# A change to a kernel

A Trainium2 kernel in raw Bass. Each change is traced through the code before it is run; then its result is given, and at the end why.

## The inputs

From the reference program:

~~~python
D_MODEL = 1024
BATCH = 1
SEQ = 512
DEPTH = 2
DEC_BATCH = 8
DEC_SEQ = 4
PAST_LEN = 1024
PAGE_SIZE = 128
N_BRANCH = 4
D_BR = D_MODEL // N_BRANCH
HEAD_DIM = 64
N_HEADS = D_BR // HEAD_DIM
CONV_W = 3
POOL_WINDOWS = (2, 4, 8, 16)
POOL_GROUP = D_BR // len(POOL_WINDOWS)
POOL_CTX = max(POOL_WINDOWS) - 1
RANK_W = D_MODEL // 16
RANK_A = D_MODEL // 16
RANK_G = D_MODEL // 8
D_CONV_IN = 3 * D_BR
D_RWKV_IN = 3 * D_BR + RANK_W + RANK_A + RANK_G
D_POOL_IN = D_BR
D_SB_IN = 3 * D_BR
D_IN = D_CONV_IN + D_RWKV_IN + D_POOL_IN + D_SB_IN
IN_SPLITS = (D_CONV_IN, D_CONV_IN + D_RWKV_IN, D_CONV_IN + D_RWKV_IN + D_POOL_IN)
RWKV_SPLITS = (D_BR, 2 * D_BR, 3 * D_BR, 3 * D_BR + RANK_W, 3 * D_BR + RANK_W + RANK_A)
D_FF = ((8 * D_MODEL // 3 + 127) // 128) * 128
N_MOD = 9
SB_BLOCK = 128
SB_BIAS_INIT = -8.0
EPS = 1e-6
LNX_EPS = 64e-5
kernel_name = 'hybrid_conv_rwkv7_pool_stickbreak_step'
~~~

The reference program's inputs, by name, type and shape:

~~~text
x_prompt: float32 [1, 512, 1024]
x_sample: float32 [8, 4, 1024]
c_prompt: float32 [1, 1024]
c_sample: float32 [8, 1024]
cache_k: float32 [2, 80, 128, 4, 64]
cache_v: float32 [2, 80, 128, 4, 64]
page_table: int32 [8, 8]
state_conv: float32 [2, 8, 2, 256]
state_shift: float32 [2, 8, 1024]
state_wkv: float32 [2, 8, 4, 64, 64]
state_pool: float32 [2, 8, 15, 256]
ada_w: float32 [2, 1024, 9216]
ada_b: float32 [2, 9216]
norm_g: float32 [2, 3, 1024]
w_ffn_up: float32 [2, 2, 1024, 5632]
w_ffn_down: float32 [2, 2, 2816, 1024]
w_in: float32 [2, 1024, 2816]
conv_w: float32 [2, 3, 256]
rwkv_mu: float32 [2, 1024]
rwkv_w0: float32 [2, 256]
rwkv_w2: float32 [2, 64, 256]
rwkv_a0: float32 [2, 256]
rwkv_a2: float32 [2, 64, 256]
rwkv_g2: float32 [2, 128, 256]
rwkv_k_k: float32 [2, 256]
rwkv_k_a: float32 [2, 256]
rwkv_r_k: float32 [2, 256]
rwkv_lnx_g: float32 [2, 256]
rwkv_lnx_b: float32 [2, 256]
pool_w: float32 [2, 4, 64, 64]
pool_scale: float32 [2, 256]
q_norm_g: float32 [2, 64]
k_norm_g: float32 [2, 64]
sb_bias: float32 [2, 4]
w_gate: float32 [2, 4, 1024, 1024]
w_branch: float32 [2, 4, 256, 1024]
w_out: float32 [2, 1024, 1024]
~~~

## The kernel

This version passes the check below. Parts that the changes do not touch are left out, as marked.

~~~python
from contextlib import ExitStack
import numpy as np
import concourse.bass as bass
from concourse import mybir
F32 = mybir.dt.float32
I32 = mybir.dt.int32
ALU = mybir.AluOpType
ACT = mybir.ActivationFunctionType
P = 128
D_MODEL, DEPTH = 1024, 2
KT = D_MODEL // P
TP, NSEQ, TD = 512, 8, 4
TS = NSEQ * TD
T = TP + TS
HALF = T // 2
# ... lines 16 to 21 left out
NIN = D_IN // P
# ... lines 23 to 89 left out
            "M3": (10, 14)}[name][q]
UP_ACT = {"copy": (1, 2), "gate1": (3, 5), "gate2": (4, 6)}
UP_DVE = {"U2": (1, 6), "U3": (2, 8), "third": (3, 9), "c21": (4, 10), "c12": (5, 11), "hid": (7, 12)}
SEG = {0: (0, 0, 512), 1: (1, 0, 384), 2: (2, 0, 256), 3: (1, 384, 128)}
OFF = {kt: 512 * b + c for kt, (b, c, _) in SEG.items()}
BRANCH_ORDER = (2, 0, 3, 1)
BRANCH_ROWS = (4, 0, 6)
FILLS = 48
SPLIT = (2, 10)
PLAIN_FILLS = FILLS - 4 * (SPLIT[1] - SPLIT[0])
# ... lines 100 to 107 stand in the diff
    return f if f < 4 * SPLIT[0] else f - 4 * (SPLIT[1] - SPLIT[0])
ADA_FIRST, ADA_UP = 8, 28
CHUNK = 4
assert ADA_FIRST + ADA_UP == 9 * CHUNK
PAIRS = 10
SINGLE = FT - 2 * PAIRS
QUARTER = HALF // 2
HID_ROOM = (8, 9, 10, 11, 12, 13, 14, 4, 5, 6, 7, 0, 1, 2, 3)
MOD_ORDER = (0, 1, 2, 3, 4, 6, 7, 5, 8)
def chunk_of(l, f, r):
# ... lines 118 to 121 left out
    before = [(a, b, c) for a in range(DEPTH) for b in range(2) for c in range(1, PAIRS + 1)
              if (a, b, c) < (l, f, r) and chunk_of(a, b, c) is not None]
# ... lines 124 to 127 left out
    before = [1 for a in range(DEPTH) for b in range(3) if (a, b) < (l, n) and norm_chunk(a, b) is not None]
# ... lines 129 to 175 left out
def last_part(l, stage, n):
    if stage == "in":
        k = 4 * n + 4
    elif stage == "gate":
# ... lines 180 to 185 left out
    def __init__(self, sem, per_layer, credit=0, unit=1):
        self.sem, self.per_layer, self.credit, self.unit = sem, per_layer, credit, unit
    def upto(self, layer, n):
        return layer * (self.per_layer * self.unit) + (n * self.unit + self.credit)
def build(nc, xT, cT, cst_d, lp_d, pages_d, w_ada, w_up, w_down, w_in, w_gate, w_branch, w_out,
          cache_d, x_kept, o_y, o_k, o_v, o_conv, o_shift, o_wkv, o_pool):
    ctx = ExitStack()
    with ctx:
# ... lines 194 to 199 left out
        proj = sb("proj", [P, NIN, T])
# ... lines 201 to 211 left out
        hid, merged = proj, proj
# ... lines 213 to 284 left out
        r_, k_, v_ = y[:, 2:4, :], proj[:, 16:18, :], proj[:, 18:20, :]
        xt2 = proj[:, 20:22, :]
        kkv, bv = proj[:, 8:10, :], proj[:, 10:12, :]
        gg, bon = proj[:, 12:14, :], proj[:, 14:16, :]
# ... lines 289 to 307 left out
        rtail = sb("rtail", [P, 3 * 256 + 4 + 16])
        sat = rtail[:, 0:256]
        sbd = rtail[:, 256:512].rearrange("p (f n) -> p f n", f=2)
        stmp = rtail[:, 512:768].rearrange("p (f n) -> p f n", f=2)
        pend = rtail[:, 768:772].rearrange("p (f n) -> p f n", f=2)
        pends = rtail[:, 772:788].rearrange("p (f n) -> p f n", f=2)
# ... lines 314 to 322 left out
        side_rooms = (side, proj[:, 14:18, :].rearrange("p a n -> p (a n)")[:, 0:PANEL])
        def front_room(i):
            if i < 2:
                return ws[:, PANEL * i:PANEL * i + PANEL]
            v = y[:, 0:4, :] if i == 7 else proj[:, 4 * i - 8:4 * i - 4, :]
            return v.rearrange("p a n -> p (a n)")[:, 0:PANEL]
        def mod_room(n, k):
# ... lines 330 to 332 left out
            return proj[:, a:a + 4, :].rearrange("p a n -> p (a n)")[:, 0:PANEL]
# ... lines 334 to 342 left out
        pair_gate1, pair_gate2 = gt[:, 0, :], gt[:, 1, :]
        gate1, gate2 = gt[:, 0, 0:HALF], gt[:, 0, HALF:T]
        c12, c21 = gt[:, 1, 0:HALF], gt[:, 1, HALF:T]
        in_first, in_second, in_third = last_inner[:, :], masked_room[:, 544:544 + HALF], rtail[:, 512:512 + HALF]
        ps = ctx.enter_context(nc.psum_tensor("ps", [P, 8, 512], F32))
        ahead = ws[:, 1024:2048].rearrange("p (s k m) -> p s k m", s=2, k=4)
        def ahead_sum(i):
            return ahead[:, i] if i < 2 else wsum1[:, i]
        def up_act(engine, l, f, q, name):
            engine.wait_ge(wi_act.sem, wi_act.upto(l, 6 * f + UP_ACT[name][q]))
        def up_dve(engine, l, f, q, name):
# ... lines 354 to 359 stand in the diff
            if i == 2:
                return (tsum[:, t, 0:2, QUARTER:HALF] if t else u[:, 4:6, QUARTER:HALF])
            if t == 0:
                v = stage_out[:, 0:HALF] if i == 3 else rtail[:, HALF * i:HALF * i + HALF]
                return v.rearrange("p (k n) -> p k n", k=2)
            n = 3 * (t - 1) + (0, 1, None, 2)[i]
            v = proj[:, 20 + n // 2, HALF * (n % 2):HALF * (n % 2) + HALF] if n < 4 else \
                u[:, n - 4, HALF:T] if n < 8 else last_inner[:, :]
            return v.rearrange("p (k n) -> p k n", k=2)
        def hid_sum(c, i, k):
            if c == 0 and (i, k) == (3, 3):
# ... lines 371 to 375 left out
            return hid_sums[2][:, 4 * (0, 2, 3, 1)[i] + k, :]
        def split_tok(i, k):
            return mix_tok[:, i, k, :]
        def split_sums(l, g):
            gate, room = (load_number(l, "gate", 2 * g + i) % R for i in range(2))
            a21 = ring[:, gate, 0:4 * 256].rearrange("p (k m) -> p k m", k=4)[:, :, P:256]
            s1, s2, s4 = (ring[:, room, 512 * i:512 * i + 512].rearrange("p (k m) -> p k m", k=4) for i in (1, 2, 3))
            return s1, s2, a21, s4
        def in_out(j, c, hf):
            return proj[:, 2 * IN_ORDER[j] + c, hf * HALF:hf * HALF + HALF]
# ... lines 386 to 392 stand in the diff
            w = ring[:, load_number(l, "in", j) % R, :].rearrange("p (k m) -> p k m", k=KT)
            return w[:, 0:4, 0:P], w[:, 4:8, 0:P], w[:, 0:4, P:256], w[:, 4:8, P:256]
        def in_products(engine, l, j, n):
            engine.wait_ge(is_pe.sem, is_pe.upto(l, 6 * IN_SPLIT.index(j) + n))
        def in_weights(engine, l, j, n):
            engine.wait_ge(is_weights.sem, is_weights.upto(l, 3 * IN_SPLIT.index(j) + n))
        def in_act(engine, l, j, name):
            engine.wait_ge(is_act.sem, is_act.upto(l, len(IN_ACT) * IN_SPLIT.index(j) + IN_ACT[name]))
        def in_dve(engine, l, j, name):
            engine.wait_ge(is_dve.sem, is_dve.upto(l, len(IN_DVE) * IN_SPLIT.index(j) + IN_DVE[name]))
# ... lines 403 to 506 left out
        in_done = signal("proj_halves", 44)
# ... lines 508 to 512 left out
        is_weights = signal("in_weight_sums", 3 * len(IN_SPLIT))
        is_last = signal("in_last_weight_sums", len(IN_SPLIT))
        is_pe = signal("in_products", 6 * len(IN_SPLIT))
        is_act = signal("in_scalar", len(IN_ACT) * len(IN_SPLIT))
        is_dve = signal("in_vector", len(IN_DVE) * len(IN_SPLIT))
# ... lines 518 to 535 left out
        vt_act = signal("v_tokens", 1)
# ... lines 537 to 674 left out
        def _(pool):
            pool.dma_start(pages[:, :], pages_d).then_inc(pages_loaded.sem, 16)
            pool.wait_ge(pages_loaded.sem, 16)
            for l in range(DEPTH):
# ... lines 679 to 686 left out
                def block_sums(stage, place, unit, n):
# ... lines 688 to 692 left out
                    elif stage in ("down0", "down1") and place == 1:
                        pair_pe(pool, l, int(stage[-1]), PAIRS, "4.3")
                    elif l or unit >= 2:
# ... lines 696 to 715 left out
                def first_ahead_sums(f):
# ... lines 717 to 719 left out
                    elif l:
# ... lines 721 to 818 left out
                    pool.wait_ge(x_saved.sem, x_saved.upto(l, 1))
                    pool.wait_ge(up_done.sem, up_done.upto(l, U0[1] + 16))
                    pool.wait_ge(us_done.sem, us_done.upto(l, 2))
                    nc.gpsimd.tensor_tensor(mix_tok[:, 0], b12, b11, ALU.subtract).then_inc(sp_sums.sem, 1)
                    pool.wait_ge(sp_sums.sem, sp_sums.upto(l, 1))
                    nc.gpsimd.tensor_tensor(mix_tok[:, 1], b22, mix_tok[:, 0], ALU.subtract).then_inc(sp_sums.sem, 1)
                    pool.wait_ge(sp_sums.sem, sp_sums.upto(l, 2))
                    nc.gpsimd.tensor_tensor(mix_tok[:, 3], b21, mix_tok[:, 1], ALU.subtract).then_inc(sp_sums.sem, 1)
                    nc.gpsimd.tensor_tensor(mix_tok[:, 2], b22, b12, ALU.subtract).then_inc(sp_sums.sem, 1)
                def in_weight_sums(j):
                    panel_wait(pool, l, "in", j)
# ... lines 830 to 836 stand in the diff
                        in_products(pool, l, 9, 5)
                    nc.gpsimd.tensor_tensor(s1, a21, a22, ALU.add).then_inc(is_weights.sem, 1)
                    in_weights(pool, l, j, 1)
                    nc.gpsimd.tensor_tensor(s2, s1, a11, ALU.subtract).then_inc(is_weights.sem, 1)
                    nc.gpsimd.tensor_tensor(a21, a11, a21, ALU.subtract).then_inc(is_weights.sem, 1)
                def in_last_weight_sum(j):
                    a11, a12, a21, a22 = in_blocks(l, j)
                    in_products(pool, l, j, 3)
                    in_weights(pool, l, j, 2)
                    nc.gpsimd.tensor_tensor(a12, a12, in_rooms(j)[1], ALU.subtract).then_inc(is_last.sem, 1)
                def split_weight_sums(g):
# ... lines 848 to 855 left out
                    done = 4 * (g - SPLIT[0])
                    nc.gpsimd.tensor_tensor(s1, a21, a22, ALU.add).then_inc(sp_weights.sem, 1)
                    pool.wait_ge(sp_weights.sem, sp_weights.upto(l, done + 1))
                    nc.gpsimd.tensor_tensor(s2, s1, a11, ALU.subtract).then_inc(sp_weights.sem, 1)
                    nc.gpsimd.tensor_tensor(s3, a11, a21, ALU.subtract).then_inc(sp_weights.sem, 1)
                    pool.wait_ge(sp_weights.sem, sp_weights.upto(l, done + 2))
                    nc.gpsimd.tensor_tensor(s4, a12, s2, ALU.subtract).then_inc(sp_weights.sem, 1)
                weight_sums(0)
                pool.wait_ge(x_done.sem, x_done.upto(l, 8))
                in_weight_sums(1)
                mix_token_sums()
# ... lines 867 to 873 stand in the diff
                        pool.dma_start(to[a:a + HD, :, :], proj[HD - a:P - a, at:at + 2, 0:TP])\
                            .then_inc(qk_turned.sem, 16)
                cache_loads(4, 16)
                in_weight_sums(7)
                in_weight_sums(8)
                cache_loads(16, 20)
                in_weight_sums(9)
                cache_loads(20, 24)
                in_last_weight_sum(7)
                cache_loads(24, 28)
                in_last_weight_sum(8)
                cache_loads(28, 32)
                in_last_weight_sum(9)
                in_weight_sums(10)
                in_last_weight_sum(10)
# ... lines 889 to 897 left out
        def _(pe_):
# ... lines 899 to 914 left out
            def sum_squares(l, n):
                if n:
                    pe_.wait_ge(dn_act.sem, dn_act.upto(l, 4 * n))
                elif l:
# ... lines 919 to 960 left out
            def ffn(l, f):
# ... lines 962 to 964 left out
                elif l:
# ... lines 966 to 991 left out
                def pair(r):
# ... lines 993 to 1035 left out
                    def five(a):
                        if first:
                            up_dve(pe_, l, f, a, "c12")
# ... lines 1039 to 1041 left out
                    if first:
                        up_dve(pe_, l, f, 1, "c21")
# ... lines 1044 to 1110 left out
                up_dve(pe_, l, f, 0, "U2")
# ... lines 1112 to 1116 left out
                up_dve(pe_, l, f, 0, "U3")
# ... lines 1118 to 1123 left out
                up_dve(pe_, l, f, 1, "U2")
# ... lines 1125 to 1127 left out
                up_dve(pe_, l, f, 1, "U3")
# ... lines 1129 to 1135 left out
            def seven(l, d):
                f, chunks, half_rows = d // 2, SEVEN_CHUNKS[d], (DOWN_K, 4, DOWN_K)[d]
                def free_bank(p, j):
# ... lines 1139 to 1146 left out
                    elif d == 1:
# ... lines 1148 to 1151 left out
                    elif p == 1:
                        pe_.wait_ge(mod_act.sem, mod_act.upto(l, 9 + 2 * (l + 1 < DEPTH) if f else 7))
                    elif j == 0:
                        pe_.wait_ge(mod_done.sem, mod_done.upto(l, 9 + 2 * (l + 1 < DEPTH) if f else 7))
                    elif j in (1, 4):
                        pair_dve(pe_, l, f, PAIRS, "4.7")
                    elif j in (2, 5):
# ... lines 1159 to 1161 left out
                for p in range(4):
                    for c, (k0, n) in enumerate(chunks):
# ... lines 1164 to 1170 left out
                        def tok(half, n0):
                            return lambda k: proj[:, half * half_rows + k0 + k, n0:n0 + HALF]
# ... lines 1173 to 1200 left out
                        elif c == 0:
# ... lines 1202 to 1259 left out
                    tile(3, ring[:, sb, :], P, y, 2, 2).then_inc(part.sem, 1)
            pe_.wait_ge(csil_done.sem, 1)
            for l in range(DEPTH):
                if l == 0:
                    pe_.wait_ge(x_done.sem, x_done.upto(l, 0))
                ffn(l, 0)
                sum_squares(l, 1)
                norm_modulation(l, 1)
                def halves_in(a, b):
                    for n in range(a, b):
# ... lines 1270 to 1276 stand in the diff
                            pe_.wait_ge(us_done.sem, us_done.upto(l, 2))
                        for k in range(KT):
                            if n == 0:
                                wait_u(l, 1, k + 1)
                            m = mm(ps[:, 4 + n % 2, 0:HALF], ring[:, load_number(l, "in", j) % R,
                                                                       k * 256 + c * P:k * 256 + c * P + P],
                                   u[:, k, hf * HALF:hf * HALF + HALF], start=k == 0, stop=k == KT - 1)
                        m.then_inc(part.sem, 1)
                def split_in(j, a, b):
                    A, B, C = IN_BANKS[j]
                    a11, a12, a21, a22 = in_blocks(l, j)
                    s1, s2 = in_rooms(j)
                    def product(bank, w, v, start, frees=False):
                        for k in range(4):
                            m = mm(ps[:, bank, 0:HALF], w[:, k, :], v(k), start=start and k == 0, stop=k == 3, skip=True)
                            if frees and k == 0:
                                m.then_inc(part.sem, 1)
                        return m
                    def tok(k0, n0):
                        return lambda k: u[:, k0 + k, n0:n0 + HALF]
                    def sums(i):
                        return lambda k: mix_tok[:, i, k, :]
                    for n in range(a, b):
                        if n == 0:
                            panel(l, "in", j)
                            pe_.wait_ge(in_done.sem, in_done.upto(l, 4 * j - 4))
                            product(A, a11, tok(0, 0), True).then_inc(is_pe.sem, 1)
                        elif n == 1:
                            in_weights(pe_, l, j, 2)
                            pe_.wait_ge(sp_sums.sem, sp_sums.upto(l, 2))
                            product(B, s2, sums(1), True, True).then_inc(is_pe.sem, 1)
                        elif n == 2:
                            in_act(pe_, l, j, "first")
                            product(A, a12, tok(4, 0), False).then_inc(is_pe.sem, 1)
                        elif n == 3:
                            in_weights(pe_, l, j, 3)
                            pe_.wait_ge(sp_sums.sem, sp_sums.upto(l, 4))
# ... lines 1314 to 1319 stand in the diff
                        elif n == 5:
                            in_dve(pe_, l, j, "U3")
                            product(B, a22, sums(3), False, True).then_inc(is_pe.sem, 1)
                        else:
                            pe_.wait_ge(is_last.sem, is_last.upto(l, IN_SPLIT.index(j) + 1))
                            in_dve(pe_, l, j, "c22")
                            product(C, a12, tok(4, HALF), False).then_inc(part.sem, 1)
                halves_in(0, 4)
                split_in(1, 0, 7)
                turn_modulation(l, norm_chunk(l, 1))
                split_in(2, 0, 7)
                pe_.wait_ge(qk_sq.sem, qk_sq.upto(l, 2))
                pe_.wait_ge(mod_done.sem, mod_done.upto(l, 8))
                for i in range(3):
                    if i:
# ... lines 1335 to 1341 stand in the diff
                for tt in range(4):
                    for ft in range(2):
                        nc.tensor.transpose(ps[:, 2 + tt // 2, (tt % 2) * 256 + ft * P:(tt % 2) * 256 + ft * P + P],
                                            proj[:, P_V + ft, tt * P:tt * P + P], cmat(IDENT))
                for ft in range(2):
# ... lines 1347 to 1353 stand in the diff
                def fill(f, a=0, b=10):
                    g, c, hf = f // 4, f // 2 % 2, f % 2
                    slots = [load_number(l, "gate", 2 * g + i) % R for i in range(2)]
                    cols = slice(hf * HALF, hf * HALF + HALF)
                    for j in range(a, b):
                        gate = j < KT
                        if j in (0, KT) and f % 4 == 0:
                            panel(l, "gate", 2 * g + j // KT)
                        if j == 0:
                            if f == 4 * SPLIT[1]:
                                split_act(pe_, l, SPLIT[1] - 1, "g11")
# ... lines 1365 to 1379 left out
                def split_fill(g, n):
# ... lines 1381 to 1408 left out
                    elif n == 1:
# ... lines 1410 to 1414 left out
                    elif n == 2:
                        split_act(pe_, l, g, "first")
                        product(4, raw(4, 0), tok(4, 0), False)
                    elif n == 3:
                        pe_.wait_ge(sp_weights.sem, sp_weights.upto(l, ready + 3))
                        pe_.wait_ge(sp_sums.sem, sp_sums.upto(l, 4))
                        split_dve(pe_, l, g, "U2")
# ... lines 1422 to 1428 left out
                    elif n == 4:
                        if not first:
                            split_dve(pe_, l, g - 1, "c12")
                        product(7, weights(s1), sums(0), True)
                    elif n == 5:
                        split_dve(pe_, l, g, "U3")
# ... lines 1435 to 1437 left out
                    elif n == 6:
                        pe_.wait_ge(sp_weights.sem, sp_weights.upto(l, ready + 4))
                        split_dve(pe_, l, g, "c22")
                        product(7, weights(s4), tok(4, HALF), False)
                    else:
                        split_dve(pe_, l, g, "c21")
# ... lines 1444 to 1446 left out
                def scores(h):
# ... lines 1448 to 1451 left out
                    for kt in range(NTT):
# ... lines 1453 to 1455 left out
                        else:
                            m = mm(ps[:, b, c0:c0 + w], proj[own, P_K + ft, kt * P:kt * P + P],
                                   proj[own, P_Q + ft, kt * P:TP])
# ... lines 1459 to 1472 left out
                def new_scores():
                    for n in range(4):
                        m = mm(ps[:, 7, 0:TS], qs[:, n, :], proj[:, P_K + n % 2, TP:T], start=n == 0,
                               stop=n == 3, skip=True)
                    m.then_inc(se_pe.sem, 1)
                def cache_values(turn):
                    odd, hf = turn // 2, turn % 2
                    for j in range(4):
                        pe_.wait_ge(cache_loaded[j].sem, cache_loaded[j].upto(l, 16 + 4 * (turn + 1)))
                    for pg in range(4):
                        for j in range(4):
                            m = mm(ps[group(j), 6, odd * 256:odd * 256 + 256], keyT[:, 4 * hf + pg, group(j)],
                                   cache[:, j, pg, :], start=False, stop=turn == 3 and pg == 3, skip=True)
                            if pg == 3:
                                m.then_inc(cache_used.sem, 1)
# ... lines 1488 to 1494 stand in the diff
                    def within(kt):
                        b, c0, w = SEG[kt]
                        mm(ps[:, b, c0:c0 + w], cmat(TRI), sp[:, OFF[kt]:OFF[kt] + w], start=True, stop=kt == NTT - 1,
                           skip=True)
                    def behind(kt):
                        b, c0, w = SEG[kt]
                        return mm(ps[:, b, c0 + P:c0 + w], cmat(CAUS if kt else ONES),
                                  sp[:, OFF[kt + 1]:OFF[kt + 1] + w - P], start=False, stop=True, skip=True)
                    within(3)
                    within(0)
# ... lines 1505 to 1511 left out
                    halves_in(3 * h + 17, 3 * h + 18)
# ... lines 1513 to 1524 left out
                    if h < NH - 1:
                        halves_in(3 * h + 18, 3 * h + 20)
                halves_in(27, 28)
# ... lines 1528 to 1539 left out
                for turn in range(4):
                    cache_values(turn)
                    if turn < 3:
                        split_in(7 + turn, 0, 7)
                split_in(10, 0, 4)
# ... lines 1545 to 1548 left out
                pe_.wait_ge(in_done.sem, in_done.upto(l, 40))
# ... lines 1550 to 1552 left out
                split_in(10, 4, 7)
                pe_.wait_ge(in_done.sem, in_done.upto(l, 44))
# ... lines 1555 to 1733 left out
                split_dve(pe_, l, SPLIT[1] - 1, "c12")
# ... lines 1735 to 1791 left out
        def _(act):
# ... lines 1793 to 1812 left out
            def seven(l, d):
# ... lines 1814 to 1816 left out
                for p in range(4):
# ... lines 1818 to 1820 left out
                    elif d == 1:
# ... lines 1822 to 1855 left out
            def ffn(l, n):
# ... lines 1857 to 1875 left out
                for q in range(SINGLE):
                    up_pe(act, l, n, q, "M2")
                    act.wait_ge(h_done.sem, h_done.upto(l, n * FT + q))
                    f(gate1, ps[:, 3 * q, 0:HALF], ACT.Silu).then_inc(wi_act.sem, 1)
                    up_dve(act, l, n, q, "c12")
                    f(gate2, c12, ACT.Silu).then_inc(wi_act.sem, 1)
                for r in range(1, PAIRS + 1):
                    pair(r)
                seven(l, 2 * n)
            act.wait_ge(cond_loaded.sem, 16)
            f(csil[:, :, :], csil[:, :, :], ACT.Silu).then_inc(csil_done.sem, 1)
            for l in range(DEPTH):
                own[0] = 0
# ... lines 1889 to 1902 stand in the diff
                    act.wait_ge(in_done.sem, in_done.upto(l, 4 * i + 4))
                    f(sqk[:, 2 * i:2 * i + 2, :], proj[:, P_Q + 2 * i:P_Q + 2 * i + 2, :], ACT.Square)\
                        .then_inc(qk_sq.sem, 1)
                in_copies(2)
                def log_of_sum(i, b):
                    scale, at = (1.0, BIAS + 1) if i < 2 else (1.0 / HD, BIAS)
                    return f(halves(sqk[:, i, :]), pair(b), ACT.Ln, scale=scale, bias=cst[:, at:at + 1])
                act.wait_ge(qk_sum.sem, qk_sum.upto(l, 1))
# ... lines 1911 to 1916 stand in the diff
                f(sqk[:, :, :], sqk[:, :, :], ACT.Exp, scale=-0.5).then_inc(qk_rt.sem, 1)
# ... lines 1918 to 1923 stand in the diff
                def log1p_exp(a, b, ready):
                    link(l, f(b, a, ACT.Abs))
                    link(l, f(b, b, ACT.Exp, scale=-1.0))
                    return f(b, b, ACT.Ln, bias=1.0)
                def split_gates(g, name, v):
                    split_dve(act, l, g, name)
                    f(v, v, ACT.Sigmoid).then_inc(sp_act.sem, 1)
                def gates(a, b):
                    for n in range(a, b):
                        act.wait_ge(part.sem, part.upto(0, PART0[l]["gate"] + 2 * n + 1))
# ... lines 1934 to 1936 left out
                for h in range(NH):
# ... lines 1938 to 1948 left out
                        act.wait_ge(se_dve.sem, se_dve.upto(l, 2))
                        f(bk, zk, ACT.Abs)
                        link(l, f(bn[:, :], zn[:, :], ACT.Abs))
                        f(bk, bk, ACT.Exp, scale=-1.0)
                        link(l, f(bn[:, :], bn[:, :], ACT.Exp, scale=-1.0))
                        f(bk, bk, ACT.Ln, bias=1.0)
                        f(bn[:, :], bn[:, :], ACT.Ln, bias=1.0).then_inc(se_act.sem, 1)
                    if h == 3:
                        act.wait_ge(se_dve.sem, se_dve.upto(l, 3))
                        f(zk, zk, ACT.Exp)
                        f(zn[:, :], zn[:, :], ACT.Exp).then_inc(se_act.sem, 1)
                act.wait_ge(se_pe.sem, se_pe.upto(l, 2))
                f(bk[:, 0:512], ps[:, 6, :], ACT.Copy).then_inc(se_act.sem, 1)
                for j in IN_SPLIT[2:]:
                    in_copies(j)
                act.wait_ge(pool_pe.sem, pool_pe.upto(l, 1))
                for ft in range(2):
                    m = f(halves(y[:, 4 + ft, :]), pair(ft), ACT.Identity, scale=col(PSC + ft))
                m.then_inc(pool_out.sem, 1)
                gates(0, 1)
                act.wait_ge(rp_dve.sem, rp_dve.upto(l, 1))
                f(xt2[0:64, 0, :], xt2[0:64, 0, :], ACT.Tanh).then_inc(rp_act.sem, 1)
                f(xt2[:, 1, :], xt2[:, 1, :], ACT.Sigmoid).then_inc(rp_act.sem, 1)
                gates(1, 2)
                act.wait_ge(so_ready.sem, so_ready.upto(l, 3))
                act.dma_start(o_conv[l], so_conv).then_inc(stored.sem, 16)
                act.dma_start(o_pool[l], so_pool).then_inc(stored.sem, 16)
# ... lines 1976 to 1997 left out
                for tt in range(NTT):
# ... lines 1999 to 2021 left out
                    if tt:
                        split_gates(g0 - 1, "c12", split_second)
# ... lines 2024 to 2033 left out
                    split_gates(g0, "c22", split_third)
                    act.wait_ge(rw_pe.sem, tile_pe(9))
                    copy_two()
                    split_gates(g0, "c21", split_first)
                    split_gates(g0, "c12", split_second)
# ... lines 2039 to 2044 left out
                    split_gates(g0 + 1, "c22", split_third)
                    split_gates(g0 + 1, "c21", split_first)
                split_gates(SPLIT[1] - 1, "c12", split_second)
# ... lines 2048 to 2092 left out
        def _(dve):
# ... lines 2094 to 2099 left out
            def tt_(out, a, b, op):
                return V.tensor_tensor(out, a, b, op)
# ... lines 2102 to 2143 left out
            def hidden_sums(l, n, c, i):
# ... lines 2145 to 2153 left out
                elif i == 1:
                    dve.wait_ge(h_sums.sem, h_sums.upto(l, ready + 1))
                    tt_(sums(1), block(1, HALF), sums(0), SUB).then_inc(h_sums.sem, 1)
                elif i == 2:
# ... lines 2158 to 2229 left out
            def ffn(l, n):
# ... lines 2231 to 2313 left out
                for q in range(SINGLE):
# ... lines 2315 to 2320 left out
                    up_dve(dve, l, n, q, "U3")
                    tt_(third_out, third_out, ps[:, bz, 0:HALF], ADD).then_inc(wi_dve.sem, 1)
                    up_pe(dve, l, n, q, "M4")
                    tt_(c21, up_first[q], ps[:, by, 0:HALF], ADD).then_inc(wi_dve.sem, 1)
                    up_pe(dve, l, n, q, "M3")
                    tt_(c12, second_out, ps[:, bz, 0:HALF], ADD).then_inc(wi_dve.sem, 1)
                    if q == 0:
                        up_dve(dve, l, n, 0, "c12")
                        second(1)
                    up_dve(dve, l, n, q, "c21")
                    up_act(dve, l, n, q, "gate1")
                    tt_(hid[:, q, 0:HALF], gate1, c21, MUL).then_inc(wi_dve.sem, 1)
                    up_act(dve, l, n, q, "gate2")
                    tt_(hid[:, q, HALF:T], gate2, third_out, MUL).then_inc(h_done.sem, 1)
                for r in range(1, PAIRS + 1):
                    pair(r)
                for i in range(4):
                    hidden_sums(l, n, 1, i)
                if n == 0:
                    modulation_factors(l, 7, (1,), (16,))
                for i in range(4):
                    hidden_sums(l, n, 2, i)
                seven(l, 2 * n)
# ... lines 2344 to 2349 stand in the diff
                    "p (f s t) -> p f s t", f=2, s=NSEQ))
                link(l, V.tensor_copy(pes[:, :, :, CTX:], z[:, :, TP:T].rearrange("p f (s t) -> p f s t",
                                                                                  s=NSEQ)))
                V.tensor_copy(so_pool[:, :, 0:CTX], pe[:, :, TP:TP + CTX])
                V.tensor_copy(so_pool[:, :, CTX:].rearrange("p f (s t) -> p f s t", s=NSEQ),
                              pes[:, :, :, TD:TD + CTX]).then_inc(so_ready.sem, 1)
                s2, s4 = window_2, y[:, 0:2, :]
                s8, s16 = masked_room[:, 0:T], rtail[:, 0:512]
                tt_(s2[:, :, 0:526], pe[:, :, 0:526], pe[:, :, 1:527], ADD)
                link(l, tt_(s2s[:, :, :, :], pes[:, :, :, 0:18], pes[:, :, :, 1:19], ADD))
                in_sum(l, 7, "U2")
# ... lines 2361 to 2366 left out
                in_sum(l, 7, "U3")
# ... lines 2368 to 2370 left out
                for ft, po, sp_, ss_, w in groups:
                    r = slice(po, po + 64)
                    if (ft, po) == (1, 0):
                        in_sum(l, 7, "c22")
# ... lines 2375 to 2377 left out
                in_sum(l, 7, "c21")
                link(l, m)
                tt_(pd[:, :, 0:16], fix[:, :, :], pe[:, :, CTX:CTX + 16], SUB).then_inc(pool_in.sem, 1)
                in_sum(l, 7, "c12")
            def conv(l):
                b_, c_, xv = proj[:, 0:2, :], proj[:, 2:4, :], proj[:, 4:6, :]
# ... lines 2384 to 2393 left out
                for tap in range(3):
# ... lines 2395 to 2405 left out
                    if tap == 0:
                        in_sum(l, 8, "U2")
                    if tap == 2:
                        in_sum(l, 8, "U3")
                tt_(y[:, 0:2, :], y[:, 0:2, :], b_, MUL)
                in_sum(l, 8, "c22")
            def qk_norm(l):
                dve.wait_ge(qk_rt.sem, qk_rt.upto(l, 1))
                k, q = proj[:, P_K:P_K + 2, :], proj[:, P_Q:P_Q + 2, :]
# ... lines 2415 to 2446 left out
            def split_second_sum(l, g):
# ... lines 2448 to 2450 left out
                split_add(l, g, "U2", split_second, split_first, 6, 2)
            def split_third_sum(l, g):
                split_add(l, g, "U3", split_third, split_first, 6, 4)
# ... lines 2454 to 2457 left out
            def split_sum_22(l, g):
                split_dve(dve, l, g, "U3")
                split_add(l, g, "c22", split_third, split_third, 7, 5)
            def split_sum_21(l, g):
                split_add(l, g, "c21", split_first, split_first, 6, 6)
# ... lines 2463 to 2466 left out
            def split_sum_12(l, g):
                split_dve(dve, l, g, "U2")
                split_add(l, g, "c12", split_second, split_second, 7, 7)
# ... lines 2470 to 2479 left out
            def evict(l, a, b):
                for n in range(a, b):
                    j, c, hf = in_half(n)
                    dve.wait_ge(part.sem, part.upto(0, PART0[l]["in"] + n + 1))
                    V.tensor_copy(proj[:, 2 * IN_ORDER[j] + c, hf * HALF:hf * HALF + HALF], ps[:, 4 + n % 2, 0:HALF])\
                        .then_inc(in_done.sem, 1)
            def in_sum(l, j, name):
                A, B, C = IN_BANKS[j]
                if name == "U2":
                    if j > IN_SPLIT[0]:
# ... lines 2490 to 2496 stand in the diff
                elif name == "c22":
                    in_products(dve, l, j, 5)
                    in_dve(dve, l, j, "U3")
                    tt_(in_out(j, 1, 1), in_third, ps[:, C, 0:HALF], ADD).then_inc(is_dve.sem, 1)
                elif name == "c21":
                    in_products(dve, l, j, 6)
                    tt_(in_out(j, 1, 0), in_first, ps[:, B, 0:HALF], ADD).then_inc(is_dve.sem, 1)
# ... lines 2504 to 2510 stand in the diff
                    if h:
                        dve.wait_ge(at_dve.sem, at_dve.upto(l, 3 * h))
                    ts(zb[:, :], bank_run(0), col(SBB + h), ADD).then_inc(at_dve.sem, 1)
                def softplus(h):
                    dve.wait_ge(at_act.sem, at_act.upto(l, 3 * h if h else 1))
                    link(l, stt(sp[:, :], zb[:, :], 0.0, sa[:, :], MAX, ADD))
                    for kt in range(NTT):
                        d = sp[:, OFF[kt]:OFF[kt] + P]
                        m = tt_(d, d, cst[:, CAUS:CAUS + P], MUL)
                    m.then_inc(at_dve.sem, 1)
# ... lines 2521 to 2540 left out
                    for t in (2, 1, 0):
                        link(l, tt_(by_key[:, :, t], by_key[:, :, t], by_key[:, :, t + 1], ADD))
                    link(l, V.tensor_reduce(newsum[:, :], by_key[:, :, 0], mybir.AxisListType.X, ADD))
                    link(l, tt_(bk[:, 0:1], bk[:, 0:1], newsum[:, :], ADD))
                def sample_exponents():
                    link(l, V.tensor_tensor_scan(bk, cst[:, ONES:ONES + 1].to_broadcast([P, 1024]), bk, 0.0, MUL, ADD))
                    tt_(zk, zk, bk, SUB)
                    link(l, tt_(zn[:, :], zn[:, :], bn[:, :], SUB))
                    tt_(zn[:, :], zn[:, :], cst[:, NEWN:NEWN + TS], ADD).then_inc(se_dve.sem, 1)
                logits(0)
# ... lines 2551 to 2557 stand in the diff
                        evict(l, 3 * h + 17, 3 * h + 18)
                    if h < NH - 1:
                        logits(h + 1)
                        if h == 2:
                            dve.wait_ge(cache_used.sem, cache_used.upto(l, 16))
                            ts(zk, ps[:, 6:8, :].rearrange("p b n -> p (b n)"), col(SBR), ADD)\
                                .then_inc(se_dve.sem, 1)
                        softplus(h + 1)
                        evict(l, 3 * h + 18, 3 * h + 20)
                        if h == 2:
                            exponents(3)
                            sample_softplus()
                            evict(l, 26, 27)
                            sample_exponents()
                            evict(l, 27, 28)
# ... lines 2573 to 2580 left out
                in_sum(l, 8, "c21")
                in_sum(l, 8, "c12")
                token_shift(l, 2)
                for name in ("U2", "U3", "c22", "c21", "c12"):
                    in_sum(l, 9, name)
# ... lines 2586 to 2591 left out
                in_sum(l, 10, "U2")
                in_sum(l, 10, "U3")
# ... lines 2594 to 2599 left out
                for name in ("c22", "c21", "c12"):
                    in_sum(l, 10, name)
            def token_shift(l, a):
                pr = proj[:, P_RWKV:P_RWKV + 8, :]
                b, xs = a + 2, r_ if a == 0 else proj[:, P_Q + a - 2:P_Q + a, :]
                pv = pr[:, a:b, :]
                prs, xss = (v[:, :, TP:T].rearrange("p f (s t) -> p f s t", s=NSEQ) for v in (pv, xs))
                dve.wait_ge(in_done.sem, in_done.upto(l, 28 + 2 * a + 4))
# ... lines 2608 to 2616 left out
            def rwkv_pre(l):
                token_shift(l, 6)
                dve.wait_ge(rp_dve.sem, rp_dve.upto(l, 1))
                sh = proj[:, P_RWKV:P_RWKV + 8, :]
# ... lines 2621 to 2810 left out
            def gate_sums(l, i):
# ... lines 2812 to 2816 left out
                elif i == 1:
                    dve.wait_ge(g_sums.sem, g_sums.upto(l, 1))
                    tt_(to(1), b22, to(0), SUB).then_inc(g_sums.sem, 1)
                elif i == 2:
# ... lines 2821 to 2895 left out
            for l in range(DEPTH):
                own[0] = 0
                dve.wait_ge(lp_loaded.sem, lp_loaded.upto(l, 1))
                ffn(l, 0)
                if l == 0:
                    dve.wait_ge(mask_loaded.sem, 16)
                dve.wait_ge(lp_rest_loaded.sem, lp_rest_loaded.upto(l, 1))
                norm(l, 1)
                evict(l, 0, 4)
                for name in ("U2", "U3", "c22", "c21", "c12"):
                    in_sum(l, 1, name)
                keep_modulation(l, norm_chunk(l, 1))
                for name in ("U2", "U3", "c22", "c21", "c12"):
                    in_sum(l, 2, name)
# ... lines 2910 to 2918 stand in the diff
                rwkv_sample(l)
                group_norm(l)
                last_gates(l)
                seven(l, 1)
                ffn(l, 1)
                assert own[0] == VEC_LINKS, ("VEC_LINKS", own[0])
def kernel(**a):
    import concourse.bacc as bacc
    from concourse.bass_utils import run_bass_kernel_spmd
    a = {k: np.asarray(v) for k, v in a.items()}
    L = DEPTH
# ... lines 2930 to 3000 left out
~~~

## The check

Each version is built for the chip and then run in the instruction-level simulator with its race detector on. The run must end, and the outputs must be finite and agree with the reference within bounds. A version can fail by a data race, a semaphore race, a deadlock, NaN or inf, wrong values, a read of memory that it has not written, or a refusal by the build. The simulator fills memory that was never written with NaN and refuses most reads of bytes that still belong to an earlier tile.

## Change 1, to the kernel above

~~~diff
--- before.py
+++ after.py
@@ -100,8 +100,8 @@
 SPLIT_PE = {"B00": 1, "B11": 2, "B10": 3}
 SPLIT_ACT = {n: i + 1 for i, n in enumerate(("first", "g11", "g22", "g21", "g12"))}
 SPLIT_DVE = {n: i + 1 for i, n in enumerate(("U2", "U3", "m11", "c22", "c21", "m22", "c12", "m21", "m12"))}
-IN_SPLIT = (1, 2, 7, 8, 9, 10)
-IN_BANKS = {1: (0, 1, 2), 2: (4, 5, 3), 7: (1, 2, 3), 8: (4, 5, 7), 9: (1, 2, 3), 10: (4, 5, 7)}
+IN_SPLIT = (1, 2, 3, 7, 8, 9, 10)
+IN_BANKS = {1: (0, 1, 2), 2: (4, 5, 3), 3: (4, 5, 3), 7: (1, 2, 3), 8: (4, 5, 7), 9: (1, 2, 3), 10: (4, 5, 7)}
 IN_ACT = {"first": 1, "c11": 2}
 IN_DVE = {"U2": 1, "U3": 2, "c22": 3, "c21": 4}
 def plain_fill(f):
@@ -354,6 +354,8 @@
             engine.wait_ge(wi_dve.sem, wi_dve.upto(l, 12 * f + UP_DVE[name][q]))
         def up_pe(engine, l, f, q, name):
             engine.wait_ge(wi_pe.sem, wi_pe.upto(l, 7 * unit_of(f"up{f}", 0) + up_product(q, name)))
+        def in_second_room(j):
+            return rtail[:, 0:HALF] if j == 3 else in_second
         def inner_room(v, i):
             return v[:, i // 2, 0, i % 2]
         def inner_tok(t, i):
@@ -386,7 +388,7 @@
         def in_rooms(j):
             if j == 10:
                 return in_s1, in_s2
-            v = proj[:, 14:16, :] if j == 9 else y[:, {1: 0, 2: 2, 7: 2, 8: 4}[j]:, :][:, 0:2]
+            v = proj[:, 14:16, :] if j == 9 else y[:, {1: 0, 2: 2, 3: 4, 7: 2, 8: 4}[j]:, :][:, 0:2]
             v = v.rearrange("p a n -> p (a n)")[:, 0:1024].rearrange("p (s k m) -> p s k m", s=2, k=4)
             return v[:, 0], v[:, 1]
         def in_blocks(l, j):
@@ -830,7 +832,7 @@
                     a11, a12, a21, a22 = in_blocks(l, j)
                     s1, s2 = in_rooms(j)
                     if j == 7:
-                        pool.wait_ge(in_done.sem, in_done.upto(l, 12))
+                        pool.wait_ge(in_done.sem, in_done.upto(l, 16))
                     elif j == 9:
                         pool.wait_ge(se_dve.sem, se_dve.upto(l, 3))
                     elif j == 10:
@@ -867,7 +869,9 @@
                 in_last_weight_sum(1)
                 in_weight_sums(2)
                 in_last_weight_sum(2)
+                in_weight_sums(3)
                 cache_loads(0, 4)
+                in_last_weight_sum(3)
                 for to, at, ready in ((k_turned, P_K, kn_ready), (q_turned, P_Q, qp_done)):
                     pool.wait_ge(ready.sem, ready.upto(l, 1))
                     for a in (0, HD):
@@ -1270,7 +1274,9 @@
                         j, c, hf = in_half(n)
                         if n % 4 == 0:
                             panel(l, "in", j)
-                        if n >= 2:
+                        if n == 16:
+                            in_act(pe_, l, 3, "c11")
+                        elif n >= 2:
                             pe_.wait_ge(in_done.sem, in_done.upto(l, n - 1))
                         if n == 2:
                             wait_u(l, 1, 16)
@@ -1314,6 +1320,8 @@
                             in_dve(pe_, l, j, "U2")
                             product(B, a21, sums(2), False, True).then_inc(is_pe.sem, 1)
                         elif n == 4:
+                            if j == 3:
+                                pe_.wait_ge(vt_act.sem, vt_act.upto(l, 1))
                             if j == 7:
                                 pe_.wait_ge(at_act.sem, at_act.upto(l, 12))
                             product(C, s1, sums(0), True).then_inc(is_pe.sem, 1)
@@ -1335,7 +1343,7 @@
                         pe_.wait_ge(in_done.sem, in_done.upto(l, 12))
                     m = tile((0, 1, 3)[i], cmat(BLK), 0, sqk, i, 1)
                 m.then_inc(qk_sum.sem, 1)
-                halves_in(12, 13)
+                split_in(3, 0, 2)
                 pe_.wait_ge(qk_ms.sem, qk_ms.upto(l, 1))
                 tile(0, cmat(BLK), 0, sqk, 3, 1).then_inc(qk_sum.sem, 1)
                 pe_.wait_ge(in_done.sem, in_done.upto(l, 12))
@@ -1347,7 +1355,7 @@
                     m = nc.tensor.transpose(ps[0:TS, 6, ft * P:ft * P + P], proj[:, P_V + ft, TP:T],
                                             cmat(IDENT))
                 m.then_inc(vt_pe.sem, 1)
-                halves_in(13, 15)
+                split_in(3, 2, 5)
                 pe_.wait_ge(vt_act.sem, vt_act.upto(l, 1))
                 pe_.wait_ge(kn_ready.sem, kn_ready.upto(l, 1))
                 pe_.wait_ge(qp_done.sem, qp_done.upto(l, 1))
@@ -1488,7 +1496,8 @@
                 scores(0)
                 new_scores()
                 cache_scores(0)
-                halves_in(15, 17)
+                split_in(3, 5, 7)
+                halves_in(16, 17)
                 for h in range(NH):
                     po = HD * (h % 2)
                     pe_.wait_ge(at_dve.sem, at_dve.upto(l, 3 * h + 2))
@@ -1889,14 +1898,18 @@
                 ffn(l, 0)
                 norm(l, 1)
                 copy_modulation(l, norm_chunk(l, 1), norm_used, norm_number(l, 1, CHUNK - 1))
-                def in_copies(j):
+                def in_first_copy(j):
                     before = IN_SPLIT.index(j) - 1
                     in_products(act, l, j, 1)
                     if before >= 0:
                         in_dve(act, l, IN_SPLIT[before], "c21")
                     f(in_first, ps[:, IN_BANKS[j][0], 0:HALF], ACT.Copy).then_inc(is_act.sem, 1)
+                def in_second_copy(j):
                     in_products(act, l, j, 3)
                     f(in_out(j, 0, 0), ps[:, IN_BANKS[j][0], 0:HALF], ACT.Copy).then_inc(is_act.sem, 1)
+                def in_copies(j):
+                    in_first_copy(j)
+                    in_second_copy(j)
                 for i in range(2):
                     if i:
                         in_copies(1)
@@ -1911,6 +1924,7 @@
                 log_of_sum(0, 0)
                 log_of_sum(1, 1)
                 log_of_sum(2, 3).then_inc(qk_ms.sem, 1)
+                in_first_copy(3)
                 act.wait_ge(qk_sum.sem, qk_sum.upto(l, 2))
                 log_of_sum(3, 0).then_inc(qk_ms.sem, 1)
                 act.wait_ge(qk_ms.sem, qk_ms.upto(l, 2))
@@ -1918,6 +1932,7 @@
                 act.wait_ge(vt_pe.sem, vt_pe.upto(l, 1))
                 f(vtok[:, 0:4, :], ps[:, 2:4, :], ACT.Copy)
                 f(vtok[0:TS, 4, :], ps[0:TS, 6, 0:256], ACT.Copy).then_inc(vt_act.sem, 1)
+                in_second_copy(3)
                 act.wait_ge(kn_ready.sem, kn_ready.upto(l, 1))
                 act.dma_start(o_k[l], proj[:, P_K:P_K + 2, :]).then_inc(kv_stored.sem, 16)
                 act.dma_start(o_v[l], proj[:, P_V:P_V + 2, :]).then_inc(kv_stored.sem, 16)
@@ -2344,6 +2359,7 @@
             def pooling(l):
                 z = proj[:, P_POOL:P_POOL + 2, :]
                 dve.wait_ge(wkv_stored.sem, wkv_stored.upto(l, 0))
+                in_act(dve, l, 3, "c11")
                 V.memset(pe[:, :, 0:CTX], 0.0)
                 V.tensor_copy(pe[:, :, CTX:], z[:, :, 0:TP])
                 V.tensor_copy(pes[:, :, :, 0:CTX], lp[:, SPOOL:SPOOL + 2 * NSEQ * CTX].rearrange(
@@ -2490,7 +2506,7 @@
                         dve.wait_ge(in_done.sem, in_done.upto(l, 4 * j))
                     in_act(dve, l, j, "first")
                     in_products(dve, l, j, 2)
-                    tt_(in_second, in_first, ps[:, B, 0:HALF], ADD).then_inc(is_dve.sem, 1)
+                    tt_(in_second_room(j), in_first, ps[:, B, 0:HALF], ADD).then_inc(is_dve.sem, 1)
                 elif name == "U3":
                     in_products(dve, l, j, 4)
                     tt_(in_third, in_first, ps[:, B, 0:HALF], ADD).then_inc(is_dve.sem, 1)
@@ -2504,7 +2520,7 @@
                 else:
                     in_act(dve, l, j, "c11")
                     dve.wait_ge(part.sem, part.upto(0, PART0[l]["in"] + 4 * j + 4))
-                    tt_(in_out(j, 0, 1), in_second, ps[:, C, 0:HALF], ADD).then_inc(in_done.sem, 4)
+                    tt_(in_out(j, 0, 1), in_second_room(j), ps[:, C, 0:HALF], ADD).then_inc(in_done.sem, 4)
             def attention(l):
                 def logits(h):
                     dve.wait_ge(at_pe.sem, at_pe.upto(l, 3 * h if h else 1))
@@ -2551,7 +2567,9 @@
                 dve.wait_ge(se_pe.sem, se_pe.upto(l, 1))
                 ts(zn[:, :], ps[:, 7, 0:TS], col(SBR), ADD).then_inc(se_dve.sem, 1)
                 softplus(0)
-                evict(l, 15, 17)
+                in_sum(l, 3, "c21")
+                in_sum(l, 3, "c12")
+                evict(l, 16, 17)
                 for h in range(NH):
                     if h < NH - 1:
                         exponents(h)
@@ -2910,9 +2928,10 @@
                 modulation_factors(l, 8, (2,), ())
                 dve.wait_ge(stored.sem, stored.upto(l, 0))
                 V.memset(qs[:, :, :], 0.0)
-                evict(l, 12, 13)
+                in_sum(l, 3, "U2")
                 qk_norm(l)
-                evict(l, 13, 15)
+                in_sum(l, 3, "U3")
+                in_sum(l, 3, "c22")
                 attention(l)
                 rwkv_pre(l)
                 rwkv_tiles(l)
~~~

### Trace

1. Hunks in order.
 - `IN_SPLIT` gains 3, with `IN_BANKS[3] = (4, 5, 3)`.
 - `in_second_room(3)` is `rtail[:, 0:HALF]`, and the weight-sum room is `y[:, 4:6]`.
 - Pool: the wait for j 7 goes from `in_done` 12 to 16. Weight sums for 3 are placed around `cache_loads(0, 4)`.
 - PE: `halves_in(16, ...)` waits `in_act(3, "c11")`, n 4 of j 3 waits `vt_act`, and `halves_in(12..16)` becomes `split_in(3, ...)` in three pieces.
 - ACT: `in_copies` is divided in two, and j 3's copies are placed early.
 - DVE: `pooling` waits "c11", U2/c12 use the new room, and the evictions of 12 to 15 become `in_sum(3, ...)`.

2. Numbering. The index of 3 is 2, of 7 is 3, of 8 is 4. So `is_pe` for j 3 runs 13..18, `is_weights` 7..9, `is_act` 5 ("first") and 6 ("c11"), `is_dve` 9..12. For j 7, `is_act` must mean 7 ("first") and 8 ("c11"). Per-layer totals come from `len(IN_SPLIT)`: `is_act` 14, `is_pe` 42.

3. Do `part` and `in_done` still count? `split_in` adds to `part` at n 1, 3, 5 (`frees`) and n 6, which is four, as four halves did. c12 adds 4 to `in_done`, 12 to 16. `evict(l, 16, 17)` then makes 17, and PE's n 18 waits 17. The counts agree.

4. Is bank 4 free at n 0 of j 3? The built-in wait is only `in_done` 4*3-4 = 8, yet j 2 also used bank 4. The `sqk` tiles just before wait `in_done.upto(l, 12)` under `if i`, and j 2's c12 itself waits for j 2's c11. PE therefore holds the order before `split_in(3, 0, 2)`.

5. Is bank 3 free at n 4? The V transposes write banks 2 and 3, and ACT reads them with `f(vtok[:, 0:4, :], ps[:, 2:4, :], ACT.Copy)`, after which the next ACT instruction raises `vt_act`. The added `vt_act` wait closes this; the Trainium skill's PSUM page makes a same-bank overlap of two engines an error, so the wait matters.

6. After j 3: n 16 writes bank 4 and waits `is_act` 6, ACT's last planned read of it. n 17 writes bank 5 and waits `in_done` 16, which follows c21's read of bank 5 on DVE. Both close.

7. Can the added waits lock? Pool: `in_last_weight_sum(3)` waits PE's n 2, which waits ACT's first copy; that waits `is_pe` 13 and j 2's c21. DVE's U3 follows `qk_norm` and waits n 3, which needs U2 and `is_weights` 9, issued by Pool before its cache loads. n 5 waits U3. Pool's `in_done` 16 before j 7 comes from DVE after `softplus(0)`. No cycle appears in the printed lines.

8. Rooms. `y[:, 4:6]` is rewritten by j 8 on Pool, after j 7's `in_done` 16 wait on the same queue, so PE has finished reading it. Other aliases of `y`, `last_inner` and `rtail` lie in lines left out; nothing is concluded from them.

9. Who else walks `IN_SPLIT`? PE's late loop uses literals, `split_in(7 + turn, 0, 7)`, and DVE uses literals. ACT, however, has, unchanged by any hunk:
 `for j in IN_SPLIT[2:]:`
 `    in_copies(j)`
 Before, the slice was (7, 8, 9, 10). Now it is (3, 7, 8, 9, 10). Does j 3 run twice on ACT?

10. Yes. `in_first_copy(3)` and `in_second_copy(3)` already ran, bringing `is_act` to 6. After `se_pe` 2 the loop calls `in_copies(3)`. Its waits, `is_pe` 13 and 15 and `is_dve` 8, were met long ago. It copies bank 4 to `last_inner` (`is_act` 7), then bank 4 to `in_out(3, 0, 0)` (`is_act` 8). Bank 4 has by then held halves such as n 16 and n 26, not panel 3. Only then comes `in_copies(7)`, whose increments are 9 and 10.

11. Consequence for j 7, layer 0.
 - PE's n 2 does `in_act(pe_, l, 7, "first")`, a wait for 7, met by the duplicate. It then adds `a12` into bank 1, `IN_BANKS[7][0]`.
 - ACT's true first copy of bank 1 waits only `is_pe` 19 (n 0) and j 3's c21, and raises 9. Nothing orders PE's n 2 write against that read: same bank, two engines.
 - DVE's U2 likewise waits `is_act` 7 and reads `in_first`, while ACT's true copy into `last_inner` is ordered against it by nothing.

12. A second place: the duplicate's write of `in_out(3, 0, 0)` overwrites a part of panel 3's output with another panel's sums. The wait that `pooling` gained, `in_act(dve, l, 3, "c11")`, is satisfied at 6 by the first, correct copy, so it does not order `z` reads against the second write if panel 3 is the pool input, as that wait implies.

13. Could it count as a semaphore race or a hang instead? All `is_act` increments come from ACT's in-order queue, so their order is fixed; they simply mean the wrong instruction. Surplus increments release waits early and block none. Wrong values would also follow, but the unordered accesses on bank 1 and `last_inner` exist on every schedule, beginning in layer 0.

14. Weighing: the planned j 3 path closes in its printed waits; the unedited slice shifts `is_act` by two and strips j 7 of its order. The forecast is a data race, with wrong values behind it.

Verdict before the run: it fails with a data race (chance of passing: 3 in 100).

### Result

The version failed with a data race.

~~~text
RaceCondition: Single-core race (core 0)
READ(proj) without proper synchronization with prior op WRITE(proj) which is Activation instruction #162, but this READ is only synchronized with Activation instructions through #160.
Prior Instruction I-20368 : ACT Activation wait:S[in_products]>=15 out=[dt.float32@proj_set+3264:[[11968, 128], [1, 272]]] in=[dt.float32@ps_set+2048:[[4096, 128], [1, 272]], 0, 1, 0] func=ActivationFunctionType.Copy  update:S[in_scalar]++1
Current Instruction I-22993 : DVE TensorCopy out=[dt.float32@ws_set+5235:[[10760, 128], [527, 2], [1, 512]]] in=[dt.float32@proj_set+3264:[[11968, 128], [544, 2], [1, 512]]] 
~~~

## Trying a fix

Step 12 found it: Activation #162, waiting `in_products` 15, is the duplicate `in_copies(3)` write; `proj_set+3264` is row 6, the pool input. DVE I-22993, `pooling`'s copy of `z`, is ordered only through #160. The slice must start at 7, as the ACT-written parts of panel 3 are already out.

~~~diff
--- before.py
+++ after.py
@@ -1975,5 +1975,5 @@
                 act.wait_ge(se_pe.sem, se_pe.upto(l, 2))
                 f(bk[:, 0:512], ps[:, 6, :], ACT.Copy).then_inc(se_act.sem, 1)
-                for j in IN_SPLIT[2:]:
+                for j in IN_SPLIT[3:]:
                     in_copies(j)
                 act.wait_ge(pool_pe.sem, pool_pe.upto(l, 1))
~~~

Each listed panel then gets two ACT copies, so `in_scalar` rises by 14 per layer, and 7 and 8 mean panel 7. `pooling`'s wait for 6 covers the only remaining ACT write of row 6. The remaining risk is a fault that the first one hid: an alias of `y[:, 4:6]`, `last_inner` or `rtail[:, 0:HALF]` in lines left out. The printed waits close, so a pass is likely. Chance of passing: 87 in 100.

The patched version passed the check.

The run confirms that starting the slice at 7 cures the reported race and gives up no part of the change; it was simulated, not run on a chip. The patch adds no wait. "the only remaining ACT write of row 6" holds among the printed lines; lines left out may write it too. The pass shows no fault from the aliases that the forecast feared. No other printed loop slices `IN_SPLIT`.

## Why change 1 failed

By the code and the message, a counting wait covers only the increments up to its number; a later write by the same engine is not ordered by it. Before the change `IN_SPLIT[2:]` began at 7, and DVE's own evictions wrote panel 3.

By the code a chip can be harmed too (not run): other sums overwrite half a row of the pool input, in no fixed order with its read, and j 7's waits pass early.

The trace in hindsight. The forecast of a data race was right. Steps 9 and 10 decided it, and step 12 named the reported pair; its doubt, "if panel 3 is the pool input", is settled by the matching offsets. Step 14 put j 7's lost order first. That second fault, on bank 1 and `last_inner`, follows from the code, but no run reported it; in the patched version j 7 gets 7 and 8, as its waits expect (before the change it got 5 and 6). Step 8 left aliases in unprinted lines open; the patched version's pass showed no fault there.

To carry over. When an entry is inserted into a list that indexes semaphore counts, check every place that slices or indexes the list by a literal position. A shifted slice can issue the new entry's work twice and let waits pass on surplus increments.
